# A change to a kernel

A Trainium2 kernel in Tile. Each change is traced through the code before it is run; then its result is given, and at the end why.

## The inputs

From the reference program:

~~~python
D_MODEL = 1024
BATCH = 1
SEQ = 256
DEPTH = 2
CTX_LEN = 256
GRID_W = 64
HEAD_DIM = 64
ROPE_BASE = 10000.0
Q_BLOCK = 128
EPS = 1e-6
N_MOD = 9
N_BRANCH = 4
BRANCH_W = D_MODEL // 2
A_Q_HEADS = BRANCH_W // HEAD_DIM
A_KV_HEADS = 2
A_GROUP = A_Q_HEADS // A_KV_HEADS
B_CH = BRANCH_W
CONV_W = 31
C_HEADS = BRANCH_W // (2 * HEAD_DIM)
C_V_DIM = 2 * HEAD_DIM
D_GROUPS = 4
D_GROUP_CH = BRANCH_W // D_GROUPS
D_FF = 256 * ((8 * D_MODEL // 3 + 255) // 256)
ATTN_SCALE = HEAD_DIM ** -0.5
IN_SIZES = (A_Q_HEADS * HEAD_DIM, A_KV_HEADS * HEAD_DIM, A_KV_HEADS * HEAD_DIM,
            2 * B_CH,
            C_HEADS * 2 * HEAD_DIM, C_HEADS * 2 * HEAD_DIM, C_HEADS * C_V_DIM,
            D_GROUPS * D_GROUP_CH,
            N_BRANCH * D_MODEL)
IN_COLS = sum(IN_SIZES)
kernel_name = 'hybrid_prefix_dit_block'
_drawn_inputs = setup_inputs
def setup_inputs(seed: int = 0) -> dict:
    key = jax.random.key(seed)
    ks = jax.random.split(key, 21)
    def nrm(k, shape, scale):
        return jax.random.normal(k, shape, jnp.float32) * scale
    return {
        'x': nrm(ks[0], (BATCH, SEQ, D_MODEL), 1.0),
        'c': nrm(ks[1], (BATCH, D_MODEL), 1.0),
        'ctx': nrm(ks[2], (BATCH, CTX_LEN, D_MODEL), 1.0),
        'c_ctx': nrm(ks[3], (D_MODEL,), 1.0),
        'ada_w': nrm(ks[4], (DEPTH, D_MODEL, N_MOD * D_MODEL), 0.5 * D_MODEL ** -0.5),
        'ada_b': nrm(ks[5], (DEPTH, N_MOD * D_MODEL), 0.01),
        'norm_g': 1.0 + nrm(ks[6], (DEPTH, 3, D_MODEL), 0.02),
        'ffn_w1': nrm(ks[7], (DEPTH, 2, D_MODEL, D_FF), D_MODEL ** -0.5),
        'ffn_w3': nrm(ks[8], (DEPTH, 2, D_MODEL, D_FF), D_MODEL ** -0.5),
        'ffn_w2': nrm(ks[9], (DEPTH, 2, D_FF, D_MODEL), D_FF ** -0.5),
        'w_in': nrm(ks[10], (DEPTH, D_MODEL, IN_COLS), D_MODEL ** -0.5),
        'qk_norm_a': 1.0 + nrm(ks[11], (DEPTH, 2, HEAD_DIM), 0.02),
        'conv_w': nrm(ks[12], (DEPTH, CONV_W, B_CH), CONV_W ** -0.5),
        'conv_b': nrm(ks[13], (DEPTH, B_CH), 0.01),
        'conv_ln_g': 1.0 + nrm(ks[14], (DEPTH, B_CH), 0.02),
        'conv_ln_b': nrm(ks[15], (DEPTH, B_CH), 0.01),
        'diff_lam': nrm(ks[16], (DEPTH, 4, HEAD_DIM), 0.1),
        'diff_subln_g': 1.0 + nrm(ks[17], (DEPTH, C_V_DIM), 0.02),
        'w_branch': nrm(ks[18], (DEPTH, N_BRANCH, BRANCH_W, D_MODEL), BRANCH_W ** -0.5),
        'w_out': nrm(ks[19], (DEPTH, D_MODEL, D_MODEL), D_MODEL ** -0.5),
        'final_g': 1.0 + nrm(ks[20], (D_MODEL,), 0.02),
    }
def setup_inputs(seed=0):
    import zlib
    import numpy as np
    out = dict(_drawn_inputs(seed))
    spreads = {}
    factors = {'ada_b': 3.831,
     'norm_g': 6.366,
     'qk_norm_a': 8.0,
     'conv_b': 30.493,
     'conv_ln_g': 31.728,
     'conv_ln_b': 60.013,
     'diff_lam': 3.535,
     'diff_subln_g': 27.154,
     'final_g': 8.793}
    for name, (base, spread) in spreads.items():
        noise = np.random.default_rng([zlib.crc32(name.encode()), seed]).standard_normal(out[name].shape)
        drawn = base * np.exp(spread * noise) if base else spread * noise
        out[name] = jnp.asarray(drawn.astype(out[name].dtype))
    for name, factor in factors.items():
        out[name] = (out[name] * factor).astype(out[name].dtype)
    return out
~~~

## The kernel

This version passes the check below. Parts that the changes do not touch are left out, as marked.

~~~python
import math
from contextlib import ExitStack
import numpy as np
import concourse.bacc as bacc
import concourse.bass as bass
import concourse.tile as tile
from concourse import mybir
from concourse.bass_utils import run_bass_kernel_spmd
F32 = mybir.dt.float32
F32R = mybir.dt.float32r
AF = mybir.ActivationFunctionType
ALU = mybir.AluOpType
AX = mybir.AxisListType
E = mybir.EngineType
PSUM = bass.MemoryType.PSUM
L, D, FF = 2, 1024, 2816
DB, FB = D // 128, FF // 128
T = 256
EPS = 1e-6
A_Q, A_K, A_V, B_A, B_G, C_Q, C_K, C_V, D_U, GATE = (
    0, 512, 640, 768, 1280, 1792, 2304, 2816, 3328, 3840)
TAPS = 31
PAD = 15
LAT, CTX, ALL = slice(0, T), slice(T, 2 * T), slice(0, 2 * T)
N_CHUNKS = L * ((2 * 3 * DB * FB + DB * 62 + 16 * DB + 64) // 8 + 72)
def a_cols(j):
    return np.concatenate([np.arange(64 * j, 64 * j + 64), np.arange(256 + 64 * j, 256 + 64 * j + 64)])
SMALL = {}
# ... lines 29 to 36 left out
N_SMALL = _at + 24
CONSTS = {}
# ... lines 39 to 43 left out
N_CONST = _at
EARLY = CONSTS["cos"][0]
def constants():
    out = np.zeros((128, N_CONST), np.float32)
    def put(name, a):
        o, w = CONSTS[name]
        out[:, o:o + w] = a
# ... lines 51 to 55 left out
    ang = np.tile(np.concatenate([row, row, col, col], axis=1).T, (2, 1))
# ... lines 57 to 69 left out
    return out
def spread(main, *sides):
    total, at = sum(c for c, _ in main), 0.0
    done = [0] * len(sides)
    for c, step in main:
        step()
        at += c
        for i, side in enumerate(sides):
            upto = min(len(side), int(len(side) * at / total + 1e-6))
            for f in side[done[i]:upto]:
                f()
            done[i] = upto
def stepped(steps, costs):
    return [(c, lambda: next(steps)) for c in costs]
class Chunk:
    def __init__(self, hi, lo):
        self.hi, self.lo = hi, lo
    def __getitem__(self, k):
        return self.hi[:, k], self.lo[:, k]
    def wide(self, k):
        return tuple(t[:, k:k + 4].rearrange("p a b -> p (a b)") for t in (self.hi, self.lo))
class Build:
    def __init__(self, nc, tc, es, d):
        self.nc, self.tc, self.d = nc, tc, d
        self.order = []
        self.after = self.region = None
        pool = lambda name, **kw: es.enter_context(tc.tile_pool(name=name, **kw))
        self.fix = pool("fix", bufs=1)
        self.wp = pool("wp", bufs=3)
        self.tmp = pool("tmp", bufs=2)
        self.ps = pool("ps", bufs=1, space=PSUM)
        self.dram = pool("dram", bufs=1, space=bass.MemoryType.DRAM)
        f = self.fix
        self.small = f.tile([128, N_SMALL], F32, name="small")
        self.const = f.tile([128, EARLY], F32, name="const")
        self.h = f.tile([128, DB, 2 * T], F32, name="h")
        self.nh = f.tile([128, DB, 2 * T], F32R, name="nh")
        self.nl = f.tile([128, DB, 2 * T], F32R, name="nl")
        self.st = f.tile([128, DB, 32], F32, name="st")
        self.mod = [f.tile([128, 72, 2], F32, name=f"mod{l}") for l in range(L)]
        self.eps = f.tile([128, 1], F32, name="eps")
        self.zero = f.tile([128, 1], F32, name="zero")
    def sm(self, *key):
        o, w = SMALL[key if len(key) > 1 else key[0]]
        return self.small[:, o:o + w]
    def cst(self, name):
        o, w = CONSTS[name]
        return self.const[:, o:o + w] if o < EARLY else self.late[:, o - EARLY:o - EARLY + w]
    def temp(self, name, n=512):
        return self.tmp.tile([128, n], F32, tag="t", name=name, bufs=4)
    def held(self, name, n=512):
        return self.tmp.tile([128, n], F32, tag="held", name=name, bufs=2)
    def acc(self, name):
        return self.ps.tile([128, 512], F32, tag="acc", name=name, bufs=2)
    def pair(self, name):
        return self.ps.tile([128, 512], F32, tag="pair", name=name, bufs=2)
    def aux(self, name):
        return self.ps.tile([128, 512], F32, tag="aux", name=name, bufs=4)
    def raw(self, desc, pool=None, tag="raw", bufs=3):
        i = len(self.order)
        self.order.append(desc)
        r = (pool or self.wp).tile([128, 1024], F32, tag=tag, name=f"{tag}{i}", bufs=bufs)
        with self.tc.high_priority():
            self.nc.sync.dma_start(out=r, in_=self.d["wst"][i])
        return r
    def cut(self, r, low="vector", pool=None, bufs=3):
        i = len(self.order)
        with self.tc.high_priority():
            hi, lo = ((pool or self.wp).tile([128, 8, 128], F32R, tag=n, name=f"{n}{i}", bufs=bufs) for n in ("hi", "lo"))
            hv, lv = (t.rearrange("p a b -> p (a b)") for t in (hi, lo))
            self.nc.scalar.activation(out=hv, in_=r, func=AF.Copy)
            getattr(self.nc, low).tensor_tensor(out=lv, in0=r, in1=hv.bitcast(F32), op=ALU.subtract)
        return Chunk(hi, lo)
    def chunk(self, desc):
        return self.cut(self.raw(desc))
    def columns(self, name, idx, cols):
        return [(name, idx, np.arange(128 * k, 128 * k + 128), cols) for k in range(8)]
    def column(self, name, idx, cols):
        return self.chunk(self.columns(name, idx, cols))
    def mm3(self, out, w, x, start, stop):
        mm = self.nc.tensor.matmul
        mm(out, w[0], x[0], start=start, stop=False)
        mm(out, w[0], x[1], start=False, stop=False)
        mm(out, w[1], x[0], start=False, stop=stop)
    def split(self, hi, lo, src, scale=1.0):
        nc = self.nc
        nc.scalar.activation(out=hi, in_=src, func=AF.Copy, scale=scale)
        if scale == 1.0:
            nc.vector.tensor_tensor(out=lo, in0=src, in1=hi.bitcast(F32), op=ALU.subtract)
        else:
            nc.vector.scalar_tensor_tensor(out=lo, in0=src, scalar=scale, in1=hi.bitcast(F32), op0=ALU.mult,
                                           op1=ALU.subtract)
    def n(self, k, cols):
        return self.nh[:, k, cols], self.nl[:, k, cols]
    def start(self, pool):
        nc, d = self.nc, self.d
        nc.sync.dma_start(out=self.small, in_=d["small"])
        for cols in (LAT, CTX):
            nc.sync.dma_start(out=self.h[:, :, cols], in_=d["h0"][:, :, cols])
        nc.sync.dma_start(out=self.const, in_=d["const"][:, 0:EARLY])
        raw, columns, banks = [], [], {}
        first = [(f"p{n}_{i}", f"ffn_w{n}", i) for i in (0, 1) for n in (1, 3)]
        for b in range(DB):
            i = len(self.order)
            self.order += [[("ada_w", (0,), np.arange(128 * k, 128 * k + 128),
                             np.concatenate([m * D + 128 * b + 32 * g + np.arange(32) for g in range(4) for m in (0, 1)]))
                            for k in range(4 * c, 4 * c + 4)] for c in (0, 1)]
            raw.append(pool.tile([128, DB, 256], F32, tag="adaraw", name=f"adaraw{b}", bufs=DB))
            with self.tc.high_priority():
                nc.sync.dma_start(out=raw[b].rearrange("p (c k) f -> p c (k f)", c=2),
                                  in_=d["wst"][i:i + 2].rearrange("c p f -> p c f"))
            if b < len(first):
                key, name, i = first[b]
                columns.append(self.raw(self.columns(name, (0, 0), np.arange(128 * i, 128 * i + 128))))
        nc.vector.memset(self.eps, EPS)
        nc.vector.memset(self.zero, 0.0)
        nc.vector.memset(self.st, 0.0)
        nc.scalar.activation(out=self.st[:, :, 0:2], in_=self.sm("cond").rearrange("p (k s) -> p k s", s=2),
                             func=AF.Silu)
        ssum = self.held("ssum")
        for cols in (LAT, CTX):
            q = pool.tile([128, DB, T], F32, tag="q", name=f"q{cols.start}", bufs=1)
# ... lines 192 to 195 left out
        for b in range(DB + 1):
            if b < DB:
                ps = self.aux(f"ada0{b}")
                for k in range(DB):
                    for g in range(4):
                        nc.tensor.matmul(ps[32 * g:32 * g + 32, 0:64], self.st[:, k, :],
                                         raw[b][:, k, 64 * g:64 * g + 64], start=k == 0, stop=k == DB - 1)
                if b == 0:
                    r = turn()
                    parts = [self.norm_parts(0, 0, s, r[:, c]) for s, c in enumerate((LAT, CTX))]
                t = self.temp(f"adat0{b}", 64)
                nc.vector.transpose(out=t, in_=ps[:, 0:64])
                for m in (0, 1):
                    self.modulated(0, m, t[:, 32 * m:32 * m + 2].unsqueeze(1), slice(b, b + 1))
                for part in zip(*parts):
                    for f in part:
                        f(b)
            for i in range(min(b, len(first))):
                key = first[i][0]
                if i not in banks:
                    banks[i] = (self.acc, self.pair)[i % 2](key)
                for k in range(done[i], b):
                    self.mm3(banks[i], columns[i][k], self.n(k, ALL), k == 0, k == DB - 1)
                done[i] = b
            if b < len(first):
                columns[b] = self.cut(columns[b], pool=pool, bufs=4)
        self.early = {first[i][0]: banks[i] for i in banks}
        c = pool.tile([128, 2, D], F32, tag="q", name="condrow", bufs=1)
        nc.sync.dma_start(out=c, in_=d["cond"])
        nc.scalar.activation(out=c, in_=c, func=AF.Silu)
        self.cond = self.dram.tile([128, 2, D], F32, name="cond", tag="cond", bufs=1)
        nc.sync.dma_start(out=self.cond, in_=c)
    def ada(self, l, m, pool):
        nc = self.nc
        raw, st = [], {}
        def load(k):
            raw.append(self.raw([("ada_w", (l,), np.arange(128 * k, 128 * k + 128),
                                  (m * D + 32 * g + (np.arange(DB) * 128)[:, None] + np.arange(32)[None, :]).ravel())
                                 for g in range(4)], pool, "adaraw", DB - 1))
        def step(k):
            if k == 0:
                st["ps"] = self.aux(f"ada{l}{m}")
            elif k == 1:
                load(DB - 1)
            for g in range(4):
                nc.tensor.matmul(st["ps"][32 * g:32 * g + 32, 0:256], self.st[:, k, :], raw[k][:, 256 * g:256 * g + 256],
                                 start=k == 0, stop=k == DB - 1)
            if k == DB - 1:
                t = self.temp(f"adat{l}{m}", 256)
                nc.vector.transpose(out=t, in_=st["ps"][:, 0:256])
                self.modulated(l, m, t.rearrange("p (b r) -> p b r", r=32)[:, :, 0:2])
        for k in range(DB - 1):
            load(k)
        return [lambda k=k: step(k) for k in range(DB)]
    def ada_rows(self, l, ms, pool):
        nc = self.nc
        c = pool.tile([128, 2, D], F32, name="condrow")
        nc.sync.dma_start(out=c, in_=self.cond)
        def step(m, b):
            r = self.raw([("ada_w.T", (l,), m * D + 128 * b + np.arange(128), np.arange(D))])
            products = pool.tile([128, D], F32, tag="products", name=f"products{m}{b}", bufs=1)
            for s in range(2):
                nc.vector.scalar_tensor_tensor(out=products, in0=r, scalar=1.0, in1=c[:, s], op0=ALU.mult,
                                               op1=ALU.mult, accum_out=self.mod[l][:, m * DB + b, s:s + 1])
            if b == DB - 1:
                self.modulated(l, m, self.mod[l][:, m * DB:(m + 1) * DB, :])
        return [lambda m=m, b=b: step(m, b) for m in ms for b in range(DB)]
    def modulated(self, l, m, x, blocks=slice(0, DB)):
        nc = self.nc
        n = blocks.stop - blocks.start
        v = self.mod[l][:, m * DB + blocks.start:m * DB + blocks.stop, :]
        wide = lambda a: a[:, blocks].unsqueeze(2).broadcast_to([128, n, 2])
        nc.vector.tensor_tensor(out=v, in0=x, in1=wide(self.sm("ada_b", l)[:, m * DB:(m + 1) * DB]), op=ALU.add)
        if m in (1, 4, 7):
            nc.vector.scalar_tensor_tensor(out=v, in0=v, scalar=1.0,
                                           in1=wide(self.sm("norm_g", l)[:, (m // 3) * DB:(m // 3 + 1) * DB]),
                                           op0=ALU.add, op1=ALU.mult)
        elif m in (2, 8):
            nc.vector.tensor_scalar(out=v, in0=v, scalar1=0.5, scalar2=None, op0=ALU.mult)
    def square(self, b, cols):
        nc = self.nc
        n = cols.stop - cols.start
        if b == 0:
            if cols.start == 0:
                self.ssum = self.held("ssum")
            nc.scalar.activation(out=self.ssum[:, cols], in_=self.h[:, b, cols], func=AF.Square)
            return lambda: None
        s = self.aux(f"sq{b}")
        nc.scalar.activation(out=s[:, 0:n], in_=self.h[:, b, cols], func=AF.Square)
        return lambda: nc.vector.tensor_tensor(out=self.ssum[:, cols], in0=self.ssum[:, cols], in1=s[:, 0:n], op=ALU.add)
    def rstd(self, x, n, count, name, heads=1):
# ... lines 287 to 292 left out
        r = self.tmp.tile([128, 8], F32, tag="rs", name=f"{name}_s", bufs=2)
# ... lines 294 to 296 left out
        w = self.tmp.tile([128, 512], F32, tag="rstd", name=f"{name}_w", bufs=1)
        nc.vector.tensor_copy(out=w[:, 0:n].rearrange("p (m f) -> p m f", m=m),
                              in_=r[:, 0:m].unsqueeze(2).broadcast_to([128, m, n // m]))
        def turn():
            for i in range(nt):
                nc.tensor.transpose(ps[:, 128 * i:128 * i + 128], w[:, 128 * i:128 * i + 128], self.cst("ident"))
            return ps[:, 0:n]
        return turn
    def norm_parts(self, l, which, s, r, pooled=()):
        nc = self.nc
        cols = (LAT, CTX)[s]
        md = self.mod[l]
        t = {}
        def mods(b):
            i = 3 * which * DB + b
            return md[:, i + DB, s:s + 1], md[:, i, s:s + 1]
        def start(b):
            t[b] = self.temp(f"nt{b}", T)
            scale, shift = mods(b)
            if b in pooled:
                nc.vector.tensor_tensor(out=t[b], in0=self.h[:, b, cols], in1=r, op=ALU.mult)
                nc.gpsimd.tensor_scalar(out=t[b], in0=t[b], scalar1=scale, scalar2=shift, op0=ALU.mult, op1=ALU.add)
            else:
                nc.vector.scalar_tensor_tensor(out=t[b], in0=self.h[:, b, cols], scalar=scale, in1=r, op0=ALU.mult,
                                               op1=ALU.mult)
        def high(b):
            if b in pooled:
                nc.scalar.activation(out=self.nh[:, b, cols], in_=t[b], func=AF.Copy)
            else:
                nc.scalar.activation(out=self.nh[:, b, cols], in_=t[b], func=AF.Identity, bias=mods(b)[1])
        def low(b):
            hi, lo = self.nh[:, b, cols], self.nl[:, b, cols]
            if b in pooled:
                nc.gpsimd.tensor_tensor(out=lo, in0=t[b], in1=hi.bitcast(F32), op=ALU.subtract)
            else:
                nc.vector.scalar_tensor_tensor(out=lo, in0=t[b], scalar=mods(b)[1], in1=hi.bitcast(F32), op0=ALU.add,
                                               op1=ALU.subtract)
        return start, high, low
    def norm(self, l, which, s, r):
        pooled = (3, 6)
        start, high, low = self.norm_parts(l, which, s, r, pooled)
        def step(i):
            if i - 2 in pooled:
                low(i - 2)
            if i < DB:
                start(i)
            if 0 <= i - 1 < DB:
                high(i - 1)
            if i >= 2 and i - 2 not in pooled:
                low(i - 2)
        return [lambda i=i: step(i) for i in range(DB + 2)]
    def norm_rstd(self, l, which, s):
        return self.rstd(self.ssum[:, (LAT, CTX)[s]], T, D, f"n{l}{which}{s}")
    def park(self, cols):
        self.parked = self.dram.tile([DB, 128, 512], F32, name="parked", tag="parked", bufs=1)
        for b in range(DB):
            self.nc.sync.dma_start(out=self.parked[b, :, cols], in_=self.h[:, b, cols])
    def project(self, l, m, b, block, n, x, w, h0=None, warm=False):
        p = self.acc(f"pr{l}{m}{b}")
        for k in range(n):
            self.mm3(p[:, 0:w], block(b, k), [t[:, 0:w] for t in x(k)], k == 0, k == n - 1)
            if k == n - 1:
                self.epilogue(l, m, b, p, slice(0, w), h0)()
                if warm:
                    t = self.tmp.tile([128, 1], F32, tag="warm", name="warm", bufs=1)
                    self.nc.scalar.activation(out=t, in_=self.ssum[:, 0:1], func=AF.Sqrt)
            if k % 8 == 7 or k == n - 1:
                yield
    def epilogue(self, l, m, b, p, cols, h0=None):
        h = self.h[:, b]
        for s, c in enumerate((LAT, CTX)):
            if cols.start <= c.start < cols.stop:
                self.nc.vector.scalar_tensor_tensor(out=h[:, c], in0=p[:, c], scalar=self.mod[l][:, m * DB + b, s:s + 1],
                                                    in1=(h if h0 is None else h0)[:, c], op0=ALU.mult, op1=ALU.add)
        return self.square(b, cols)
    def close(self, l, m, last, block, n, x, w, h0s, closing, fill=()):
        l2, which, first = closing
        for b in last:
            for k in range(n):
                block(b, k)
        raws = [self.raw(c) for c in first]
        self.region = self.tc.manual_schedule(engines={E.PE, E.DVE, E.Activation, E.Pool})
        self.region.__enter__()
        banks = {b: (self.acc(f"pr{l}{m}{b}"), self.pair(f"prc{l}{m}{b}")) for b in last}
        def product(s, b, k):
            c = (LAT, CTX)[s]
            self.mm3(banks[b][s][:, c], block(b, k), [t[:, c] for t in x(k)], k == 0, k == n - 1)
        for b in last:
            for k in range(n):
                product(0, b, k)
            self.epilogue(l, m, b, banks[b][0], LAT, h0s.get(b))()
        todo = [(b, k) for b in last for k in range(n)] if w > T else []
        beside = [lambda a=a: product(1, *a) for a in todo] or list(fill)
        for f in beside[:4]:
            f()
        turn = self.norm_rstd(l2, which, 0)
        for f in beside[4:8]:
            f()
        self.first = [self.cut(raws[0], "gpsimd")]
        r = turn()
        for f in beside[8:]:
            f()
        steps = self.norm(l2, which, 0, r)
        if w > T:
            adds = {}
            def end(b):
                adds[b] = self.epilogue(l, m, b, banks[b][1], CTX, h0s.get(b))
            for i, b in enumerate(last):
                at = 2 + 5 * i if len(last) > 1 else len(steps)
                steps[at:at] = [lambda b=b: end(b)]
                steps[at + 3:at + 3] = [lambda b=b: adds[b]()]
        for f in steps:
            f()
        self.first.append(self.cut(raws[1]))
        rest = lambda: self.first.append(self.cut(raws[2]))
        if w > T:
            self.after = self.context(l2, which, rest)
        else:
            rest()
    def context(self, l, which, rest):
        turn = []
        def norm():
            for f in self.norm(l, which, 1, turn[0]()):
                f()
        return [lambda: (turn.append(self.norm_rstd(l, which, 1)), rest()), norm]
    def halves(self, banks, widths):
        for part in (LAT, CTX):
            for i, (p, n) in enumerate(zip(banks, widths)):
                for k in range(DB):
                    if n >= part.stop:
                        self.mm3(p[:, part], self.first[i][k], self.n(k, part), k == 0, k == DB - 1)
                    if part is LAT and (i, k) in ((0, 7), (1, 2)) and self.after:
                        self.after.pop(0)()
        self.region.__exit__(None, None, None)
    def ffn_first(self, l, j):
        return [self.columns(n, (l, j), np.arange(128 * i, 128 * i + 128))
                for n, i in (("ffn_w1", 0), ("ffn_w3", 0), ("ffn_w1", 1))]
    def ffn(self, l, j, streams, rounds, closing):
        nc = self.nc
        w = T * len(streams)
        cols = slice(0, w)
        with self.tc.tile_pool(name=f"ffn{l}{j}", bufs=1) as pool:
            gh = pool.tile([128, FB, w], F32R, name="gh")
            gl = pool.tile([128, FB, w], F32R, name="gl")
            early = self.early
            if not early:
                early = {n: p(n) for n, p in (("p1_0", self.acc), ("p3_0", self.pair), ("p1_1", self.acc))}
                self.halves(early.values(), (w, w, w))
            self.early = None
            todo = [(m, k) for m in range(DB) for k in range(FB)]
            chunks = {}
            def column(name, i, key, bank):
                if key in early:
                    return early[key]
                wk = self.column(name, (l, j), np.arange(128 * i, 128 * i + 128))
                p = bank(key)
                for k in range(DB):
                    self.mm3(p[:, cols], wk[k], self.n(k, cols), k == 0, k == DB - 1)
                return p
            def up(i):
                p1 = column("ffn_w1", i, f"p1_{i}", self.acc)
                yield
                p3 = column("ffn_w3", i, f"p3_{i}", self.pair)
                s = self.temp(f"s{i}")
                nc.scalar.activation(out=s[:, cols], in_=p1[:, cols], func=AF.Silu)
                nc.vector.tensor_tensor(out=s[:, cols], in0=s[:, cols], in1=p3[:, cols], op=ALU.mult)
                self.split(gh[:, i, cols], gl[:, i, cols], s[:, cols])
                yield
            def block(m, k):
                c, r = divmod(m * FB + k, 8)
                if c not in chunks:
                    chunks[c] = self.chunk([("ffn_w2", (l, j), np.arange(128 * k, 128 * k + 128),
                                             np.arange(128 * b, 128 * b + 128)) for b, k in todo[8 * c:8 * c + 8]])
                return chunks[c][r]
            m = 2 if j == 0 else 8
            last = DB - 1 if closing else DB
            down = lambda b: self.project(l, m, b, block, FB, lambda k: (gh[:, k], gl[:, k]), w, warm=b == DB - 2)
            main = [s for i in range(FB) for s in stepped(up(i), (8, 8))]
            main += [s for b in range(last) for s in stepped(down(b), (8, 8, 6))]
            spread(main[:8])
            spread(main[8:], self.ada_rows(*rounds, pool) if rounds else ())
            if closing:
                self.close(l, m, (last,), block, FB, lambda k: (gh[:, k], gl[:, k]), w, {}, closing)
    def mixing_first(self, l):
        return [self.columns("w_in", (l,), np.arange(c, c + 128)) for c in (A_K, A_V, B_G)]
    def mixing(self, l, closing):
        nc = self.nc
        S = 2 if l == 0 else 1
        streams = (0, 1)[:S]
        w = T * S
        cols = slice(0, w)
        lam_init = 0.8 - 0.6 * math.exp(-0.3 * l)
        with self.tc.tile_pool(name=f"mix{l}", bufs=2) as mp:
            tl = lambda tag, name, bufs, shape=(128, 512), dt=F32: mp.tile(list(shape), dt, tag=tag, name=name,
                                                                            bufs=bufs)
            early = {"ak": self.pair("ak"), "av": self.pair("av"), "bg0": self.acc("bg0")}
            self.late = mp.tile([128, N_CONST - EARLY], F32, name="late", bufs=1)
            self.halves(early.values(), (512, 512, w))
            nc.sync.dma_start(out=self.late, in_=self.d["const"][:, EARLY:])
            z = [self.h[:, m, cols] for m in range(DB)]
            self.park(cols)
            y = {}
            def y_tiles(br, i):
                if (br, i) not in y:
                    y[br, i] = (tl("yh", f"yh{br}{i}", 8, (128, w), F32R), tl("yl", f"yl{br}{i}", 8, (128, w), F32R))
                return y[br, i]
            def win(base, n, name, columns=None):
                if name in early:
                    return early[name]
                wk = self.column("w_in", (l,), np.arange(base, base + 128) if columns is None else columns)
                p = self.acc(name)
                for k in range(DB):
                    self.mm3(p[:, 0:n], wk[k], self.n(k, slice(0, n)), k == 0, k == DB - 1)
                return p
            cw = tl("cw", "cw", 1, (128, 4, TAPS))
            nc.vector.tensor_scalar(out=cw, in0=self.sm("conv_w", l).rearrange("p (i k) -> p i k", k=TAPS),
                                    scalar1=0.5, scalar2=None, op0=ALU.mult)
            conv_out = [tl(f"cv{i}", f"cv{i}", 1, (128, S, T)) for i in range(4)]
            pads, half = {}, {}
            def b_gate(i):
                p = win(B_G + 128 * i, w, f"bg{i}")
                half[i] = self.temp(f"bth{i}")
                nc.scalar.activation(out=half[i][:, 0:w], in_=p[:, 0:w], func=AF.Tanh, scale=0.5)
            def b_value(i):
                p = win(B_A + 128 * i, w, f"ba{i}")
                yp = tl("yp", f"yp{i}", 2, (128, S, T + 2 * PAD))
                nc.gpsimd.memset(yp[:, :, 0:PAD], 0.0)
                nc.gpsimd.memset(yp[:, :, PAD + T:], 0.0)
                nc.vector.scalar_tensor_tensor(out=yp[:, :, PAD:PAD + T],
                                               in0=half[i][:, 0:w].rearrange("p (s t) -> p s t", t=T), scalar=1.0,
                                               in1=p[:, 0:w].rearrange("p (s t) -> p s t", t=T),
                                               op0=ALU.add, op1=ALU.mult)
                pads[i] = yp
# ... lines 530 to 563 left out
            def conv_rstd():
                cn["r"] = self.rstd(cn["s2"][:, 0:w], w, 512, f"cln{l}")
            def conv_turn():
                cn["r"] = cn["r"]()
            def conv_norm(i):
                o = conv_out[i].rearrange("p s t -> p (s t)")
                nc.vector.tensor_tensor(out=o, in0=o, in1=cn["r"], op=ALU.mult)
                nc.gpsimd.tensor_scalar(out=o, in0=o, scalar1=self.sm("ln_g", l)[:, i:i + 1],
                                        scalar2=self.sm("ln_b", l)[:, i:i + 1], op0=ALU.mult, op1=ALU.add)
                t = self.temp(f"cth{i}")
                nc.scalar.activation(out=t[:, 0:w], in_=o, func=AF.Tanh, scale=0.5)
                nc.vector.scalar_tensor_tensor(out=o, in0=t[:, 0:w], scalar=1.0, in1=o, op0=ALU.add, op1=ALU.mult)
                yh, yl = y_tiles(1, i)
                self.split(yh, yl, o, 0.5)
            fsd, fab = {}, {}
            def f_columns(g):
                p = win(D_U + 128 * g, w, f"du{g}")
                u = self.temp(f"u{g}")
                nc.scalar.activation(out=u[:, 0:w], in_=p[:, 0:w], func=AF.Copy)
                uv = u[:, 0:w].rearrange("p (s e t) -> p s e t", e=2, t=128)
                sd = tl("e", f"sd{g}", 4, (128, S, 2, 128))
                nc.vector.tensor_tensor(out=sd[:, :, 0], in0=uv[:, :, 0], in1=uv[:, :, 1], op=ALU.add)
                nc.vector.tensor_tensor(out=sd[:, :, 1], in0=uv[:, :, 0], in1=uv[:, :, 1], op=ALU.subtract)
                fsd[g] = sd
            def f_channels(g):
                for s in range(S):
                    q = self.aux(f"fa{g}{s}")
                    for e in range(2):
                        nc.tensor.matmul(q[:, 256 * e:256 * e + 256], fsd[g][:, s, e], self.cst("chan"), start=True,
                                         stop=True)
                    a = tl("pt", f"ab{g}{s}", 4, (128, 2, 2, 128))
                    nc.scalar.activation(out=a.rearrange("p e c f -> p (e c f)"), in_=q, func=AF.Copy)
                    fab[g, s] = a
            def f_tokens(g):
                o = self.aux(f"fo{g}")
                for s in range(S):
                    for e, (cn_, sn_) in enumerate((("ce", "se"), ("co", "so"))):
                        v = o[:, 256 * s + 128 * e:256 * s + 128 * e + 128]
                        nc.tensor.matmul(v, fab[g, s][:, e, 0], self.cst(cn_), start=True, stop=False)
                        nc.tensor.matmul(v, fab[g, s][:, e, 1], self.cst(sn_), start=False, stop=True)
                yh, yl = y_tiles(3, g)
                src = o[:, 0:w].rearrange("p (s e r) -> p s r e", s=S, e=2)
                form = lambda a: a.rearrange("p (s r e) -> p s r e", s=S, e=2)
                self.split(form(yh), form(yl), src)
            def rope(t):
                rot = self.temp("rot", T)
                nc.vector.stream_shuffle(out=rot, in_=t[:, LAT], mask=[(i + 16) % 32 for i in range(32)])
                nc.vector.tensor_tensor(out=t[:, LAT], in0=t[:, LAT], in1=self.cst("cos"), op=ALU.mult)
                nc.vector.tensor_tensor(out=rot, in0=rot, in1=self.cst("sin"), op=ALU.mult)
                nc.vector.tensor_tensor(out=t[:, LAT], in0=t[:, LAT], in1=rot, op=ALU.add)
            HALF = ((slice(0, 64), slice(64, 128)), (slice(64, 128), slice(0, 64)))
            def stack_q(t, n, name):
                out = []
                for a, (own, other) in enumerate(HALF):
                    sq = tl("sq", f"{name}{a}", 4, (128, w), F32R)
                    nc.scalar.activation(out=sq[own, 0:n], in_=t[own, 0:n], func=AF.Copy)
                    nc.vector.tensor_tensor(out=sq[other, 0:n], in0=t[own, 0:n], in1=sq[own, 0:n].bitcast(F32),
                                            op=ALU.subtract)
                    out.append(sq)
                return out
            def stack_k(t, name):
                out = []
                for a, (own, other) in enumerate(HALF):
                    kh = tl("kk", f"{name}h{a}", 6, (128, 512), F32R)
                    kl = tl("kk", f"{name}l{a}", 6, (128, 512), F32R)
                    for dst in (own, other):
                        nc.scalar.activation(out=kh[dst], in_=t[own], func=AF.Copy)
                    nc.vector.tensor_tensor(out=kl[own], in0=t[own], in1=kh[own].bitcast(F32), op=ALU.subtract)
                    nc.vector.tensor_copy(out=kl[other], in_=kl[own].bitcast(F32))
                    out.append((kh, kl))
                return out
            def qk_normed(p, n, g, name):
                t, s = self.held(f"{name}t"), self.temp(f"{name}s")
                nc.scalar.activation(out=t[:, 0:n], in_=p[:, 0:n], func=AF.Copy)
                nc.scalar.activation(out=s[:, 0:n], in_=p[:, 0:n], func=AF.Square)
                turn = self.rstd(s[:, 0:n], n, 64, name, 2)
                def finish():
                    nc.vector.scalar_tensor_tensor(out=t[:, 0:n], in0=t[:, 0:n], scalar=g, in1=turn(), op0=ALU.mult,
                                                   op1=ALU.mult)
                    rope(t)
                    return t
                return finish
# ... lines 646 to 659 left out
            def scaled(e, nk, by):
                nc.vector.tensor_scalar(out=e[:, 0:nk], in0=e[:, 0:nk], scalar1=by, scalar2=None, op0=ALU.mult)
            def turned(e, nk, name):
                p = self.aux(f"tp{name}")
                for k in range(nk // 128):
                    nc.tensor.transpose(p[:, 128 * k:128 * k + 128], e[:, 128 * k:128 * k + 128], self.cst("ident"))
                t = tl("pt", f"pt{name}", 4)
                nc.scalar.activation(out=t[:, 0:nk], in_=p[:, 0:nk], func=AF.Copy)
                return t
# ... lines 669 to 672 left out
            def a_k():
                turn = qk_normed(win(A_K, 512, "ak"), 512, self.sm("qk_g", l)[:, 1:2], f"ak{l}")
                return lambda: ak.extend(stack_k(turn(), "ak"))
            def a_v():
                p = win(A_V, 512, "av")
                t = self.temp("avt")
                nc.scalar.activation(out=t, in_=p, func=AF.Copy)
                tp = self.aux("avp")
                for k in range(4):
                    nc.tensor.transpose(tp[:, 128 * k:128 * k + 128], t[:, 128 * k:128 * k + 128], self.cst("ident"))
                nc.scalar.activation(out=va.rearrange("p a b -> p (a b)"), in_=tp, func=AF.Copy)
            def a_q(j):
                aq[j] = qk_normed(win(None, w, f"aq{j}", a_cols(j)), w, qg, f"aq{l}{j}")
            def a_q_turn(j):
                aq[j] = stack_q(aq[j](), w, f"aq{j}")
            def a_scores(j, qt):
                for a in range(2):
                    e, st, nk = scores(aq[j][a], ak[a], qt, f"a{j}{qt}{a}")
                    scaled(e, nk, st[:, 1:2])
                    ae[j, qt, a] = e, nk
            def a_turn(j, qt):
                at[j, qt] = [turned(*ae[j, qt, a], f"a{j}{qt}{a}") for a in range(2)]
            def a_values(j, qt):
                yh, yl = y_tiles(0, j)
                o = self.aux(f"ao{j}{qt}")
                n, k0 = (4, 0) if qt < 2 else (2, 2)
                for k in range(n):
                    for a in range(2):
                        nc.tensor.matmul(o[64 * a:64 * a + 64, 0:128], va[:, k0 + k, 64 * a:64 * a + 64],
                                         at[j, qt][a][:, 128 * k:128 * k + 128], start=k == 0, stop=k == n - 1)
                qs = slice(128 * qt, 128 * qt + 128)
                self.split(yh[:, qs], yl[:, qs], o[:, 0:128])
# ... lines 705 to 732 left out
            def c_q(h):
                p = win(C_Q + 128 * h, w, f"cq{h}")
                t = self.held(f"cqt{h}")
                nc.scalar.activation(out=t[:, 0:w], in_=p[:, 0:w], func=AF.Copy, scale=0.125)
                rope(t)
                cq[h] = stack_q(t, w, f"cq{h}")
            def c_k(h):
                p = win(C_K + 128 * h, 512, f"ck{h}")
                t = self.held(f"ckt{h}")
                nc.scalar.activation(out=t, in_=p, func=AF.Copy)
                rope(t)
                ck[h] = stack_k(t, f"ck{h}")
            def c_scores(h, qt):
                e0, s0, nk = scores(cq[h][0], ck[h][0], qt, f"c{h}{qt}0")
                e1, s1, nk = scores(cq[h][1], ck[h][1], qt, f"c{h}{qt}1")
                nc.vector.tensor_tensor(out=s1[:, 1:2], in0=s1[:, 1:2], in1=lam[:, 2:3], op=ALU.mult)
                scaled(e1, nk, s1[:, 1:2])
                nc.vector.scalar_tensor_tensor(out=e0[:, 0:nk], in0=e0[:, 0:nk], scalar=s0[:, 1:2], in1=e1[:, 0:nk],
                                               op0=ALU.mult, op1=ALU.add)
                ce[h, qt] = e0, nk
            def c_turn(h, qt):
                ct[h, qt] = turned(*ce[h, qt], f"c{h}{qt}")
            def c_values(h, qt):
                s = qt // 2
                if qt == 0:
                    co[h] = self.held(f"oc{h}")
                oc = co[h]
                n, k0 = (4, 0) if s == 0 else (2, 2)
                o = self.aux(f"co{h}{qt}")
                for k in range(n):
                    nc.tensor.matmul(o[:, 0:128], vc[:, k0 + k, 128 * h:128 * h + 128],
                                     ct[h, qt][:, 128 * k:128 * k + 128], start=k == 0, stop=k == n - 1)
                nc.scalar.activation(out=oc[:, 128 * qt:128 * qt + 128], in_=o[:, 0:128], func=AF.Copy)
            def c_norm(h, qt):
                if qt == 2 * S - 1:
                    oc, q = co[h], self.temp(f"oq{h}")
                    nc.scalar.activation(out=q[:, 0:w], in_=oc[:, 0:w], func=AF.Square)
                    cr[h] = self.rstd(q[:, 0:w], w, 128, f"cs{l}{h}")
            def c_out(h, qt):
                if qt == 2 * S - 1:
                    oc = co[h][:, 0:w]
                    nc.vector.scalar_tensor_tensor(out=oc, in0=oc, scalar=lam[:, 3:4], in1=cr[h](), op0=ALU.mult,
                                                   op1=ALU.mult)
                    self.split(*y_tiles(2, h), oc)
            gates = {}
            def gate(br, m):
                p = win(GATE + br * D + 128 * m, w, f"g{br}{m}")
                gates[br, m] = tl("gate", f"gt{br}{m}", 3, (128, w))
                nc.scalar.activation(out=gates[br, m], in_=p[:, 0:w], func=AF.Tanh, scale=0.5)
            def branch(br, m2, first):
                rows = (lambda k: a_cols(k)) if br == 0 else (lambda k: np.arange(128 * k, 128 * k + 128))
                ch = self.chunk([("w_branch", (l, br), rows(k), np.arange(128 * m, 128 * m + 128))
                                 for m in (m2, m2 + 1) for k in range(4)])
                for m in (m2, m2 + 1):
# ... lines 787 to 792 left out
                    if not first:
                        nc.gpsimd.tensor_tensor(out=z[m], in0=t, in1=z[m], op=ALU.add)
            def finish(ms):
                for m in ms:
                    self.split(self.nh[:, m, cols], self.nl[:, m, cols], z[m], 0.5)
            def merge(br, first=False, last=False):
                out = [(8, lambda m=m: gate(br, m)) for m in range(3)]
                for m2 in range(0, DB, 2):
                    out.append((8, lambda m2=m2: branch(br, m2, first)))
                    out += [(8, lambda m=m: gate(br, m)) for m in (m2 + 3, m2 + 4) if m < DB]
                    if last and m2 >= 4:
                        out.append((0, lambda m2=m2: finish(range(6) if m2 == 4 else (m2, m2 + 1))))
                return out
            h0, columns = {}, {}
            def block(b, k):
                if b not in columns:
                    columns[b] = self.column("w_out", (l,), np.arange(128 * b, 128 * b + 128))
                return columns[b][k]
            def fetch(b):
                h0[b] = tl("pt", f"h0{b}", 4)
                nc.sync.dma_start(out=h0[b][:, cols], in_=self.parked[b, :, cols])
            mixed = lambda k: (self.nh[:, k], self.nl[:, k])
            def out_proj(b):
                fetch(b)
                next(self.project(l, 5, b, block, DB, mixed, w, h0[b], b == DB - 3))
            pairs = [(j, qt) for j in range(4) for qt in range(2 * S)]
            n = len(pairs)
            def lagged(stages, extra):
                side = []
                lag = max(d for d, _ in stages)
                for i in range(n + lag):
                    side += extra.get(i, [])
                    for d, f in stages:
                        if 0 <= i - d < n:
                            side.append(lambda f=f, a=pairs[i - d]: f(*a))
                return side
# ... lines 829 to 847 left out
            def four(g):
                return [(8, lambda: f_columns(g)), (8, lambda: f_columns(g + 1)), (8 * S, lambda: f_channels(g)),
                        (4 * S, lambda: f_tokens(g)), (8 * S, lambda: f_channels(g + 1)),
                        (4 * S, lambda: f_tokens(g + 1))]
# ... lines 852 to 861 left out
    def run(self):
        nc = self.nc
        self.region = self.tc.manual_schedule(engines={E.PE, E.DVE, E.Activation, E.Pool, E.SP})
        self.region.__enter__()
        with self.tc.tile_pool(name="first", bufs=1) as pool:
# ... lines 867 to 882 left out
    def put(key, v):
        o, w = SMALL[key]
        out[:, o:o + w] = v
# ... lines 886 to 898 left out
def kernel(**inputs):
# ... lines 900 to 909 left out
    d = {n: nc.dram_tensor(n, v.shape, F32, kind="ExternalInput").ap() for n, v in arrays.items()}
    d["wst"] = nc.dram_tensor("wst", (N_CHUNKS, 128, 1024), F32, kind="ExternalInput").ap()
    d["out"] = nc.dram_tensor("out", (128, 8, T), F32, kind="ExternalOutput").ap()
# ... lines 913 to 918 left out
        at = 0
# ... lines 920 to 932 left out
~~~

## The check

Each version is built for the chip and then run in the instruction-level simulator with its race detector on. The run must end, and the outputs must be finite and agree with the reference within bounds. A version can fail by a data race, a semaphore race, a deadlock, NaN or inf, wrong values, a read of memory that it has not written, or a refusal by the build. The simulator fills memory that was never written with NaN and refuses most reads of bytes that still belong to an earlier tile. Tile gives a tile its slot at its first write; tiles of one tag take their slots in the order in which the code first writes them, while other ready work may be reordered; a deadlock over slots is found when the kernel is built.

## Change 1, to the kernel above

~~~diff
--- before.py
+++ after.py
@@ -469,14 +469,14 @@
                                              np.arange(128 * b, 128 * b + 128)) for b, k in todo[8 * c:8 * c + 8]])
                 return chunks[c][r]
             m = 2 if j == 0 else 8
-            last = DB - 1 if closing else DB
-            down = lambda b: self.project(l, m, b, block, FB, lambda k: (gh[:, k], gl[:, k]), w, warm=b == DB - 2)
+            last = DB - 2 if closing else DB
+            down = lambda b: self.project(l, m, b, block, FB, lambda k: (gh[:, k], gl[:, k]), w, warm=b == DB - 3)
             main = [s for i in range(FB) for s in stepped(up(i), (8, 8))]
             main += [s for b in range(last) for s in stepped(down(b), (8, 8, 6))]
             spread(main[:8])
             spread(main[8:], self.ada_rows(*rounds, pool) if rounds else ())
             if closing:
-                self.close(l, m, (last,), block, FB, lambda k: (gh[:, k], gl[:, k]), w, {}, closing)
+                self.close(l, m, (DB - 2, DB - 1), block, FB, lambda k: (gh[:, k], gl[:, k]), w, {}, closing)
     def mixing_first(self, l):
         return [self.columns("w_in", (l,), np.arange(c, c + 128)) for c in (A_K, A_V, B_G)]
     def mixing(self, l, closing):
~~~

### Trace

1. The diff has one hunk, inside `ffn`.
 - `last = DB - 2 if closing else DB`: the plain `down` loop now covers output blocks b = 0..5 instead of 0..6.
 - `warm=b == DB - 3`: the Sqrt table warm-up moves from b = 6 to b = 5.
 - `self.close(l, m, (DB - 2, DB - 1), ...)`: `close` receives two blocks, 6 and 7. This touches the `hi`/`lo` tags of `wp`, the tags `acc` and `pair`, `self.ssum`, and the `ffn_w2` chunk order.

2. Warm-up. `t = self.tmp.tile([128, 1], ..., tag="warm")` is fed from `self.ssum[:, 0:1]`. At b = 5 that column was written by `square(0, ...)` at b = 0 and added to since. The tile is a scratch column that nothing printed reads, so moving it costs only time. This closes.

3. PSUM. Does `close` with two blocks overrun the banks? `banks = {b: (self.acc(...), self.pair(...)) for b in last}` makes two `acc` and two `pair` tiles, each tag with bufs=2. Their earlier holders are the `up` results and the `down` accumulators, all read before `close`. `aux` keeps its own four, so 2 + 2 + 4 = 8 banks of 2 KiB. The banks fit.

4. Epilogue order. Blocks 0..5 pass through `project`, then LAT of 6 and 7 pass through `self.epilogue(l, m, b, banks[b][0], LAT, ...)` before `norm_rstd(l2, which, 0)`. With `len(last) > 1`, CTX insertions start at 2 and 7, and both adds enter `steps` before `context` takes stream 1. All eight squares reach `ssum`. Arithmetic is complete.

5. Chunk numbering. `divmod(m * FB + k, 8)` with FB = 22: block 5 covers 110..131, hence chunks 13..16 (131 is chunk 16, slot 3). Block 6 covers 132..153, chunks 16..19. Block 7 covers 154..175, chunks 19..21. `todo` still has 176 entries and 22 chunks, so indices and `self.order` stay consistent.

6. Slots of `hi` and `lo`. `cut` uses `bufs=3`. `close` begins with `for b in last: for k in range(n): block(b, k)`, which creates every missing chunk before any product. In the old form, chunk 19 already existed and 20 and 21 were added: three live chunks, exactly three slots. Now chunk 16 exists and 17, 18, 19, 20, 21 are added: six chunks that later products read. Can the scheduler run products early enough to free a slot?

7. Chunk 19's first write, `activation(out=hv, in_=r, ...)`, needs the fourth slot in the sequence 16, 17, 18, 19, so it needs chunk 16's release. The release depends on all accessors of chunk 16. These include `product(0, 6, 0..3)` (entries 132..135). When `w > T`, `todo = [(b, k) for b in last for k in range(n)]` adds `product(1, 6, 0..3)`.

8. Order on the matrix engine. The products sit inside `manual_schedule(engines={E.PE, E.DVE, E.Activation, E.Pool})`, so PE keeps the written order. That order is `product(0, 6, 0..21)`, `product(0, 7, 0..21)`, then `beside` with `product(1, 6, 0)` first.
 - First trips: k = 0..3 read chunk 16 and can run.
 - Middle: k = 4..11 read 17 and k = 12..19 read 18; these can run too.
 - k = 20 is entry 152, in chunk 19, which is unwritten because chunk 16 still has the CTX readers.
 - Those readers stand after `product(0, 6, 20)` on PE.
 
 Chunk 19 waits for `product(1, 6, 3)`, and that waits behind `product(0, 6, 20)`, which waits for chunk 19. The cycle closes regardless of timing.

9. Is `w` = 512 on a closing call? `run` is left out. The printed code needs it: `mixing` consumes the context stream through `self.halves(early.values(), (512, 512, w))`, and the first `ffn` uses `self.n(k, ALL)` banks. `close` fills the context half of `nh` only through `self.after` under `w > T`. The FFN before each mixing must therefore close at 512. For a call at `w` = 256, `todo` is empty and chunk 16 could free after LAT k = 3, which does not help the others.

10. Could freedom before the region rescue it? The prefetch writes lie before `__enter__`, and high priority may move them, but they still need the slot. Tiles of a tag are first written in code order, so chunks 20 and 21 cannot overtake 19 either. No printed line adds buffers: `chunk` calls `self.cut(self.raw(desc))` with the default three.

11. Weighing: banks, warm-up and sums hold. The slot cycle over `hi`/`lo` is certain at the first 512-wide closing FFN and should be found while the kernel is built, before any data moves. The forecast is a deadlock; the residual doubt is the unseen `run` and how the region orders PE.

Verdict before the run: it deadlocks (chance of passing: 4 in 100).

### Result

The version deadlocked.

~~~text
DeadlockException: Deadlock detected!
Tile hi136_2826 (needed by I-2828, InstActivation from kernel.py::140) is waiting for a slot of tag 'hi' of pool 'wp' (bufs=3); all of that tag's slots are held by hi132_2782, hi134_2814, hi135_2820.
Tile raw138_2842 (needed by I-2843, InstDMACopy from kernel.py::133) is waiting for a slot of tag 'raw' of pool 'wp' (bufs=3); all of that tag's slots are held by raw135_2824, raw136_2830, raw137_2836.
If the tiles on a line above must be live at the same time, raise bufs= for their tag or give some of them another tag.
  line 913, in kernel: with tile.TileContext(nc) as tc, ExitStack() as es:
~~~

## Why change 1 failed

Another version passed the same check. Against the failing version (the hunks that bear on the fault; 2 others are left out):

~~~diff
--- before.py
+++ after.py
@@ -132,10 +132,13 @@
         with self.tc.high_priority():
             self.nc.sync.dma_start(out=r, in_=self.d["wst"][i])
         return r
-    def cut(self, r, low="vector", pool=None, bufs=3):
+    def cut(self, r, low="vector", pool=None, bufs=3, into=None):
         i = len(self.order)
         with self.tc.high_priority():
-            hi, lo = ((pool or self.wp).tile([128, 8, 128], F32R, tag=n, name=f"{n}{i}", bufs=bufs) for n in ("hi", "lo"))
+            if into is None:
+                hi, lo = ((pool or self.wp).tile([128, 8, 128], F32R, tag=n, name=f"{n}{i}", bufs=bufs) for n in ("hi", "lo"))
+            else:
+                hi, lo = (into[:, c].rearrange("p (a b) -> p a b", a=8) for c in (0, 1))
             hv, lv = (t.rearrange("p a b -> p (a b)") for t in (hi, lo))
             self.nc.scalar.activation(out=hv, in_=r, func=AF.Copy)
             getattr(self.nc, low).tensor_tensor(out=lv, in0=r, in1=hv.bitcast(F32), op=ALU.subtract)
@@ -369,30 +370,34 @@
                 self.nc.vector.scalar_tensor_tensor(out=h[:, c], in0=p[:, c], scalar=self.mod[l][:, m * DB + b, s:s + 1],
                                                     in1=(h if h0 is None else h0)[:, c], op0=ALU.mult, op1=ALU.add)
         return self.square(b, cols)
-    def close(self, l, m, last, block, n, x, w, h0s, closing, fill=()):
+    def close(self, l, m, last, block, n, x, w, h0s, closing, fill=(), early=0):
         l2, which, first = closing
-        for b in last:
-            for k in range(n):
-                block(b, k)
-        raws = [self.raw(c) for c in first]
-        self.region = self.tc.manual_schedule(engines={E.PE, E.DVE, E.Activation, E.Pool})
-        self.region.__enter__()
         banks = {b: (self.acc(f"pr{l}{m}{b}"), self.pair(f"prc{l}{m}{b}")) for b in last}
         def product(s, b, k):
             c = (LAT, CTX)[s]
             self.mm3(banks[b][s][:, c], block(b, k), [t[:, c] for t in x(k)], k == 0, k == n - 1)
-        for b in last:
-            for k in range(n):
-                product(0, b, k)
-            self.epilogue(l, m, b, banks[b][0], LAT, h0s.get(b))()
-        todo = [(b, k) for b in last for k in range(n)] if w > T else []
+        todo = [(b, k) for b in last for k in range(n)]
+        for b, k in todo[:early]:
+            product(0, b, k)
+            product(1, b, k)
+        todo = todo[early:]
+        for b, k in todo:
+            block(b, k)
+        raws = [self.raw(c) for c in first]
+        self.region = self.tc.manual_schedule(engines={E.PE, E.DVE, E.Activation, E.Pool})
+        self.region.__enter__()
+        for b, k in todo:
+            product(0, b, k)
+            if k == n - 1:
+                self.epilogue(l, m, b, banks[b][0], LAT, h0s.get(b))()
+        todo = todo if w > T else []
         beside = [lambda a=a: product(1, *a) for a in todo] or list(fill)
         for f in beside[:4]:
             f()
         turn = self.norm_rstd(l2, which, 0)
         for f in beside[4:8]:
             f()
-        self.first = [self.cut(raws[0], "gpsimd")]
+        self.first = [] if early else [self.cut(raws[0], "gpsimd")]
         r = turn()
         for f in beside[8:]:
             f()
@@ -438,6 +446,7 @@
         with self.tc.tile_pool(name=f"ffn{l}{j}", bufs=1) as pool:
             gh = pool.tile([128, FB, w], F32R, name="gh")
             gl = pool.tile([128, FB, w], F32R, name="gl")
+            spare = lambda i, name, dt: pool.tile([128, 2, D], dt, tag=f"spare{i}", name=name, bufs=1)
             early = self.early
             if not early:
                 early = {n: p(n) for n, p in (("p1_0", self.acc), ("p3_0", self.pair), ("p1_1", self.acc))}
@@ -465,8 +474,10 @@
             def block(m, k):
                 c, r = divmod(m * FB + k, 8)
                 if c not in chunks:
-                    chunks[c] = self.chunk([("ffn_w2", (l, j), np.arange(128 * k, 128 * k + 128),
-                                             np.arange(128 * b, 128 * b + 128)) for b, k in todo[8 * c:8 * c + 8]])
+                    raw = self.raw([("ffn_w2", (l, j), np.arange(128 * k, 128 * k + 128),
+                                     np.arange(128 * b, 128 * b + 128)) for b, k in todo[8 * c:8 * c + 8]])
+                    at = c - (DB * FB // 8 - 5) if closing else -1
+                    chunks[c] = self.cut(raw, into=spare(at, f"w2_{c}", F32R) if at in (0, 1) else None)
                 return chunks[c][r]
             m = 2 if j == 0 else 8
             last = DB - 2 if closing else DB
@@ -474,9 +485,10 @@
             main = [s for i in range(FB) for s in stepped(up(i), (8, 8))]
             main += [s for b in range(last) for s in stepped(down(b), (8, 8, 6))]
             spread(main[:8])
-            spread(main[8:], self.ada_rows(*rounds, pool) if rounds else ())
+            spread(main[8:-3], self.ada_rows(*rounds, spare(0, "cond", F32), spare(1, "prods", F32)) if rounds else ())
+            spread(main[-3:])
             if closing:
-                self.close(l, m, (DB - 2, DB - 1), block, FB, lambda k: (gh[:, k], gl[:, k]), w, {}, closing)
+                self.close(l, m, (DB - 2, DB - 1), block, FB, lambda k: (gh[:, k], gl[:, k]), w, {}, closing, (), 4)
     def mixing_first(self, l):
         return [self.columns("w_in", (l,), np.arange(c, c + 128)) for c in (A_K, A_V, B_G)]
     def mixing(self, l, closing):
~~~

The message names tag `hi` of pool `wp`: hi136 has no slot, and hi132, hi134 and hi135 hold all three. With 22 entries per block, blocks 6 and 7 are entries 132..175, chunks 16..21. Chunk 16 exists after block 5. The loop `for b in last: for k in range(n): block(b, k)` asks for five more, so six must serve a tag with `bufs=3`. The held tiles are likely chunks 16, 17 and 18, and hi136 chunk 19.

Within the region the matrix products keep written order. `product(0, 6, 20)` (entry 152) needs chunk 19, while chunk 16 is still needed by `product(1, 6, 0..3)`, written after all LAT products. Chunks 17 and 18 also have CTX readers there. No slot frees. The unread raw135, raw136 and raw137 then block raw138. The unchanged kernel closed only block 7: chunks 19..21, exactly three. The deciding rule is the slot limit, stated in the message, with the code's order.

The repair cures this. `early` = 4 runs both streams for entries 132..135 before the region, releasing chunk 16. `spare` with `into` moves chunks 17 and 18 out of the tag, leaving 19..21 in three slots. `self.first = [] if early` also postpones another claim on them.

On a chip. The build stops while the instructions are being ordered, so no program exists and nothing reaches a chip.

The trace in hindsight. Steps 6 to 8 decided it: six chunks against three slots, then the first product that needs an unwritten chunk while chunk 16 still has later CTX readers. Recounted, entry 152 is chunk 19 slot 0, and entries 132..135 are chunk 16. The trace did not name the `raw` line of the message, which follows from it: the loads for chunks 19..21 keep their slots until cut, so the first load of `closing` waits. Step 9 rested on left-out `run` for w = 512; the build failure fits that width, though the message does not print it. Step 10's doubt about earlier prefetch is settled: it did not help.

To carry over. When a closing stage takes more output blocks and walks them once per stream in a fixed matrix order, count the weight chunks that stay live until the second walk against the tag's `bufs`, including a chunk shared with the previous block.
